# A change to a kernel

A Trainium2 kernel in raw Bass. Each change is traced through the code before it is run; then its result is given, and at the end why.

## The inputs

From the reference program:

~~~python
D_MODEL = 1024
BATCH = 1
SEQ = 512
DEPTH = 1
DEC_BATCH = 1
DEC_SEQ = 32
PAST_LEN = 128
CHUNK = 64
Q_BLOCK = 128
H_A = 8
DH_A = 64
WA = H_A * DH_A
H_B = 8
DK_B = 64
DV_B = 128
QK_B = H_B * DK_B
V_B = H_B * DV_B
CONV_W = 4
CONV_DIM = 2 * QK_B + V_B
N_GROUPS = 4
EXPERTS_PER_GROUP = 8
N_EXPERTS = N_GROUPS * EXPERTS_PER_GROUP
TOP_K = 2
D_EXPERT = 512
MOE_BLOCK = 128
EPS = 1e-6
IN_SPLITS = (WA, WA, WA, H_A, QK_B, QK_B, V_B, H_B, H_B, V_B, D_MODEL, D_MODEL)
D_IN = 3 * WA + H_A + 2 * QK_B + V_B + 2 * H_B + V_B + 2 * D_MODEL
kernel_name = "fox_gdn_hier_moe_streaming_step"
_drawn_inputs = setup_inputs
def setup_inputs(seed: int = 0) -> dict:
    key = jax.random.key(seed)
    ks = jax.random.split(key, 32)
    f32 = jnp.float32
    L = DEPTH
    def nrm(k, shape, scale):
        return jax.random.normal(k, shape, f32) * scale
    def gain(k, shape):
        return 1.0 + 0.05 * jax.random.normal(k, shape, f32)
    dt = jnp.exp(jax.random.uniform(ks[13], (L, H_B), f32, math.log(0.001), math.log(0.1)))
    return {
        "x_prompt": nrm(ks[0], (BATCH, SEQ, D_MODEL), 1.0),
        "x_sample": nrm(ks[1], (DEC_BATCH, DEC_SEQ, D_MODEL), 1.0),
        "cache_fox_k": nrm(ks[2], (L, DEC_BATCH, PAST_LEN, H_A, DH_A), 1.0),
        "cache_fox_v": nrm(ks[3], (L, DEC_BATCH, PAST_LEN, H_A, DH_A), 1.0),
        "cache_fox_logf": jax.nn.log_sigmoid(1.0 + jax.random.normal(ks[4], (L, DEC_BATCH, PAST_LEN, H_A), f32)),
        "state_gdn": nrm(ks[5], (L, DEC_BATCH, H_B, DK_B, DV_B), 0.1),
        "state_gdn_conv": nrm(ks[6], (L, DEC_BATCH, CONV_W - 1, CONV_DIM), 1.0),
        "g_mix": gain(ks[7], (L, D_MODEL)),
        "w_in": nrm(ks[8], (L, D_MODEL, D_IN), D_MODEL ** -0.5),
        "b_f": 1.0 + 0.1 * jax.random.normal(ks[9], (L, H_A), f32),
        "g_qnorm": gain(ks[10], (L, DH_A)),
        "g_knorm": gain(ks[11], (L, DH_A)),
        "w_conv": nrm(ks[12], (L, CONV_W, CONV_DIM), CONV_W ** -0.5),
        "a_log": jnp.log(jax.random.uniform(ks[14], (L, H_B), f32, 1.0, 16.0)),
        "dt_bias": dt + jnp.log(-jnp.expm1(-dt)),
        "g_onorm": gain(ks[15], (L, DV_B)),
        "b_gate": nrm(ks[16], (L, 2 * D_MODEL), 0.1),
        "w_br_a": nrm(ks[17], (L, WA, D_MODEL), WA ** -0.5),
        "w_br_b": nrm(ks[18], (L, V_B, D_MODEL), V_B ** -0.5),
        "w_out": nrm(ks[19], (L, D_MODEL, D_MODEL), D_MODEL ** -0.5),
        "g_ffn": gain(ks[20], (L, D_MODEL)),
        "w_grp": nrm(ks[21], (L, D_MODEL, N_GROUPS), D_MODEL ** -0.5),
        "b_grp": nrm(ks[22], (L, N_GROUPS), 0.01),
        "w_exp": nrm(ks[23], (L, D_MODEL, N_EXPERTS), D_MODEL ** -0.5),
        "b_exp": nrm(ks[24], (L, N_EXPERTS), 0.01),
        "w_e1": nrm(ks[25], (L, N_EXPERTS, D_MODEL, D_EXPERT), D_MODEL ** -0.5),
        "w_e3": nrm(ks[26], (L, N_EXPERTS, D_MODEL, D_EXPERT), D_MODEL ** -0.5),
        "w_e2": nrm(ks[27], (L, N_EXPERTS, D_EXPERT, D_MODEL), D_EXPERT ** -0.5),
    }
def setup_inputs(seed=0):
    import zlib
    import numpy as np
    out = dict(_drawn_inputs(seed))
    spreads = {}
    factors = {'b_grp': 2.777, 'b_exp': 4.275}
    for name, (base, spread) in spreads.items():
        noise = np.random.default_rng([zlib.crc32(name.encode()), seed]).standard_normal(out[name].shape)
        drawn = base * np.exp(spread * noise) if base else spread * noise
        out[name] = __import__('jax').numpy.asarray(drawn.astype(out[name].dtype))
    for name, factor in factors.items():
        out[name] = (out[name] * factor).astype(out[name].dtype)
    return out
~~~

## The kernel

This version passes the check below. Parts that the changes do not touch are left out, as marked.

~~~python
from contextlib import ExitStack
import concourse.bass as bass
from concourse import mybir
DT = mybir.dt
F32, F32R, I32, U32 = DT.float32, DT.float32r, DT.int32, DT.uint32
ALU = mybir.AluOpType
ACT = mybir.ActivationFunctionType
AX = mybir.AxisListType
D = 1024
KD = D // 128
NS, NP = 32, 512
NT = NS + NP
HALF = NT // 2
# ... lines 14 to 22 left out
SLOTS = 64
MORE = (2 * NT - 1) // SLOTS
NB = NE + MORE
RING = 3
# ... lines 27 to 37 left out
C_GB = C_GA + D
class Marks:
    def __init__(self, sem, names):
        self.sem, self.at, self.made = sem, {n: i + 1 for i, n in enumerate(names)}, 0
    def mark(self, ins, name):
        self.made += 1
        assert self.at[name] == self.made, (name, self.at[name], self.made)
        return ins.then_inc(self.sem, 1)
    def wait(self, eng, name):
        eng.wait_ge(self.sem, self.at[name])
class Chain:
    def __init__(self, eng, sem, start=0):
        self.eng, self.sem, self.n = eng, sem, start
# ... lines 51 to 54 left out
class Kernel:
# ... lines 56 to 59 left out
    def sb(self, name, shape, dt=F32, ctx=None):
        size = 4
        for n in shape[1:]:
            size *= n
        size = -(-size // 32) * 32
        at = -(-self.nc.sbuf_base // 32) * 32
        for a, b in sorted(self.live):
            if at + size <= a:
                break
            at = max(at, b)
        assert at + size <= self.nc.sbuf_top, (name, size, sorted(self.live))
        span = (at, at + size)
        self.live.append(span)
        (ctx or self.top).callback(self.live.remove, span)
        return self.nc.alloc_sbuf_tensor_at(name, shape, dt, offset=at)
    def sem(self, name, ctx=None):
        s = self.nc.alloc_semaphore(name=name)
        if ctx is None:
            self.stage_sems.append(s)
        return s
# ... lines 80 to 93 left out
def build(nc, ins, outs):
    k = Kernel(nc, ins, outs)
    k.chains = {}
    with k.top:
        for which in ("vector", "scalar"):
            k.chain(None, which)
        k.gathered = [k.sem(f"b_gathered{s}", k.top) for s in range(RING)]
# ... lines 101 to 103 left out
        k.table = nc.dram_tensor("token_rows", [NT + 1, D], F32).ap()
        k.yblk = nc.dram_tensor("expert_rows", [NB * SLOTS, D], F32).ap()
        k.x = k.sb("x_rows", [128, 5, D])
        mix = k.top.enter_context(ExitStack())
        with ExitStack() as mixer:
# ... lines 109 to 123 left out
            k.ybh = k.sb("yb_hi", [128, H, NT], F32R, mixer)
            k.ybl = k.sb("yb_lo", [128, H, NT], F32R, mixer)
            k.run(attention)
            k.mh = k.sb("mix_hi", [128, KD, NT], F32R, mix)
            k.ml = k.sb("mix_lo", [128, KD, NT], F32R, mix)
            k.run(gated_sum)
        with ExitStack() as k.experts, ExitStack() as k.rings, ExitStack() as k.routing:
# ... lines 131 to 140 left out
def start(k):
# ... lines 142 to 166 left out
    k.junk = k.sb("nt_sq", [128, D], F32, k.stage)
    stat = k.sb("nt_stat", [128, 3, 5], F32, k.stage)
    xn = k.sb("nt_xn", [128, 2, D], F32, k.stage)
    g_mix = k.sb("g_mix_rows", [128, D], F32, k.stage)
# ... lines 171 to 179 left out
    with nc.Block() as block:
# ... lines 181 to 243 left out
        def _(sp):
            for t, (c0, n) in enumerate(TILES):
                src = i["x_sample"][0] if t == 0 else i["x_prompt"][0, 128 * (t - 1):128 * t, :]
                sp.dma_start(k.x[0:n, t, :], src).then_inc(x_loaded[t], 16)
                if t == 0:
                    sp.dma_start(g_mix[:], i["g_mix"].broadcast_to([128, D])).then_inc(gain, 16)
# ... lines 250 to 273 left out
        def _(a):
            c = k.chain(a, "scalar")
            a.wait_ge(early, 1)
            for t, (c0, n) in enumerate(TILES):
                a.wait_ge(x_loaded[t], 16)
                c(nc.scalar.activation(junk[0:n, :], k.x[0:n, t, :], ACT.Square, accum_out=stat[0:n, 0, t:t + 1]))
                nc.scalar.activation(rt[0:n, t:t + 1], stat[0:n, 0, t:t + 1], ACT.Sqrt, bias=k.eps[0:n, :],
                                     scale=1.0 / D).then_inc(rms, 1)
# ... lines 282 to 307 left out
def mixer_tensors(k):
    ctx = k.mixer
    k.xhi = k.sb("xhi", [128, KD, NT], F32R, ctx)
    k.xlo = k.sb("xlo", [128, KD, NT], F32R, ctx)
    k.yb_ctx = ctx.enter_context(ExitStack())
    k.yb = k.sb("yb", [128, H, NT], F32, k.yb_ctx)
    k.smt = k.sb("small_rows", [128, 5, 96], F32, ctx)
class Stream:
    def __init__(self, k, name, chunks, ctx, emptier=None, raws=RAWS, sems=None):
# ... lines 317 to 331 left out
        before = sum(1 for j in range(c) if self.emptier[j] == self.emptier[c])
# ... lines 333 to 369 left out
def convolved_projections(k):
    nc = k.nc
    ctx = k.conv_ctx
    k.cT = k.sb("conv_out", [128, NCC, NT], F32, ctx)
    with ExitStack() as ctx:
        k.sT = k.sb("small_cols", [96, NT], F32, ctx)
        tmp = k.sb("small_tmp", [96, 2, NT], F32, ctx)
# ... lines 377 to 390 left out
        def silu(a, c):
            a.wait_ge(summed, c + 1)
            nc.scalar.activation(k.cT[:, c, 0:NS], acc[:, c % 2, 0:NS], ACT.Silu)
            nc.scalar.activation(k.cT[:, c, NS:NT], acc[:, c % 2, 3 + NS:W], ACT.Silu).then_inc(act_done, 1)
        with nc.Block() as block:
# ... lines 396 to 432 left out
            def _(a):
# ... lines 434 to 440 left out
                for c in range(NCC):
# ... lines 442 to 451 left out
                    nc.scalar.activation(cin[:, c % 2, 6 + HALF:6 + NT], s.bank(c + 1, 1)[:, 0:HALF], ACT.Copy)\
# ... lines 453 to 463 left out
            def _(v):
# ... lines 465 to 473 left out
                for c in range(NCC):
# ... lines 475 to 498 left out
                    nc.vector.tensor_copy(last3[:, 3:6, c], ci[:, 3 + NT:6 + NT]).then_inc(kept, 1)
# ... lines 500 to 503 left out
class Norms:
    def __init__(self, k, name, items, ctx):
        self.k, self.items = k, items
        self.sq = k.sb(name + "_sq", [128, 4, NT], F32, ctx)
        self.rt = k.sb(name + "_rt", [128, 4, NT], F32, ctx)
# ... lines 509 to 546 left out
def delta_net(k):
    nc = k.nc
    with ExitStack() as ctx:
        beta, G, nG, Gt, eG, egl, kf = (k.sb("g_" + n, [128, 5, H], F32, ctx)
                                        for n in ("beta", "cum", "ncum", "total", "exp", "exptot", "tail"))
        GT = k.sb("g_cols", [H, NT], F32, ctx)
# ... lines 553 to 566 left out
        with nc.Block() as block:
# ... lines 568 to 595 left out
            def _(v):
# ... lines 597 to 603 left out
                c(nc.vector.tensor_copy(GT[:, NS:NT], k.bank[4][0:H, 0:NP]))
                c(nc.vector.tensor_copy(smask[:], k.later_neg[0:NS, 0:NS].unsqueeze(1).broadcast_to([NS, 4, NS])))
                c(nc.vector.tensor_copy(GTh[:], GT[:, NS:NT]))
                nc.vector.tensor_tensor(GTl[:], GT[:, NS:NT], GTh[:].bitcast(F32), ALU.subtract)
# ... lines 608 to 653 left out
        m = {n: k.marks("g_" + n, names) for n, names in dict(
            scores=ra, kq=ra, low=ral, grown=[x for x in ral if x[1] > 0], xt=mid, wt=ra, vsum=rua, upd=rua, egp=R, vT=ra,
            dec=ra, lowc=[x for x in ral if x[1] > 0], xc=mid, wtc=ra, outc=ra, egx=R, vtok=ra,
            mt=ra, at=ra, inv=ral, vnew=rua, state=rua,
            ml=ral, qd=R).items()}
        dec, mt, at, P, X, Xt, wT, vt = (k.sb("g_" + n, [128, 2, 512], F32, ctx)
                                         for n in ("dec", "mt", "at", "low", "inv", "invT", "wT", "vt"))
# ... lines 661 to 666 left out
        with nc.Block() as block:
            @block.tensor
            def _(pe):
# ... lines 670 to 716 left out
                for r in R:
                    w = width(r)
                    for l in levels(r):
                        for a in A if l >= 2 else ():
                            m["inv"].wait(pe, (r, l - 1, a))
                            if l == 2:
                                m["at"].wait(pe, (r, a))
# ... lines 724 to 757 left out
                    for u in U:
# ... lines 759 to 775 left out
                        for a in A:
# ... lines 777 to 783 left out
                            nc.tensor.matmul(bank(a, 3)[:, o], vn[0:w, a, :], at[0:w, a, o], start=first, stop=True)
# ... lines 785 to 790 left out
            def _(s):
                def decay(r, a):
                    w = width(r)
                    m["scores"].wait(s, (r, a))
                    if r >= 1:
                        m["at"].wait(s, (r - 1, a))
# ... lines 797 to 802 left out
                for r in R:
# ... lines 804 to 828 left out
                    for a in A:
# ... lines 830 to 832 left out
                        else:
                            out, src = k.yb[:, 2 * (r - 1) + a, NS:NT], bank(a, 3)[:]
                        m["outc"].mark(nc.scalar.activation(out, src, ACT.Copy), (r, a))
            @block.vector
            def _(v):
# ... lines 838 to 848 left out
                for r in R:
                    w = width(r)
                    idb = k.ident[0:w, 0:w].unsqueeze(1).broadcast_to([w, 4, w])
                    for l in levels(r):
# ... lines 853 to 866 left out
                        for a in A if l == 0 else ():
                            m["kq"].wait(v, (r, a))
                            m["at"].mark(nc.vector.tensor_tensor(at[0:w, a, 0:4 * w], bank(a, 1)[0:w, 0:4 * w],
# ... lines 870 to 891 left out
            def _(g):
                for r in R:
                    w = width(r)
                    for l in levels(r):
                        if l == 2:
# ... lines 897 to 902 left out
                            else:
                                m["qd"].mark(nc.gpsimd.tensor_tensor(qd[:], k.cT[:, r - 1, NS:NT], egp[:], ALU.mult), r)
# ... lines 905 to 924 left out
def attention(k):
    nc = k.nc
    with ExitStack() as ctx:
        fT = k.sb("fox_cols", [128, 12, NT], F32, ctx)
        with ExitStack() as inner:
            zs = k.sb("z_silu", [128, 2, NT], F32, inner)
# ... lines 931 to 993 left out
        k.yah = k.sb("ya_hi", [128, 4, NT], F32R, k.mixer)
        k.yal = k.sb("ya_lo", [128, 4, NT], F32R, k.mixer)
# ... lines 996 to 1058 left out
def fox_heads(k, fT, vt, vp, kTs, ncT):
# ... lines 1060 to 1067 left out
    with ExitStack() as ctx:
# ... lines 1069 to 1072 left out
        zero = k.sb("f_zero", [128, D], F32, ctx)
# ... lines 1074 to 1081 left out
        with nc.Block() as block:
# ... lines 1083 to 1086 left out
            def _(sp):
                sp.wait_ge(zeroed, 1)
                sp.dma_start(k.table[NT:NT + 1, :], zero[0:1, :]).then_inc(filled, 16)
                for row in range(NE * SLOTS, NB * SLOTS, 128):
                    sp.dma_start(k.yblk[row:row + 128, :], zero[:]).then_inc(filled, 16)
                sp.wait_ge(filled, 16 * (1 + MORE * SLOTS // 128))
# ... lines 1093 to 1228 left out
def gated_sum(k):
    nc = k.nc
    mh, ml = k.mh, k.ml
    with ExitStack() as ctx:
        gate = k.sb("m_gate", [128, 2, NT], F32, ctx)
        part = k.sb("m_part", [128, 2, NT], F32, ctx)
# ... lines 1235 to 1358 left out
def expert_tensors(k):
    nc, ctx = k.nc, k.experts
    sem = lambda name: k.sem(name, ctx)
    k.w1, k.w3, k.w2 = [], [], []
    k.w1_loaded, k.w3_loaded, k.w2_loaded = ([sem(f"{w}_loaded{s}") for s in range(RING)] for w in ("w1", "w3", "w2"))
    for _ in range(RING - 1):
        weight_slot(k)
    k.router_loaded = sem("router_loaded")
    k.idx = k.sb("slot_token", [SLOTS, NB], I32, ctx)
# ... lines 1368 to 1372 left out
    k.gain = k.sb("g_ffn_rows", [128, D], F32, k.routing)
    k.wr = k.sb("w_router", [128, KD, GROUPS + NE], F32, k.routing)
    k.br = k.sb("b_router", [128, GROUPS + NE], F32, k.routing)
def load_router(k, sp):
    with k.nc.allow_non_contiguous_dma(reason="router columns"):
        for dst, src in ((k.gain[:], k.i["g_ffn"].broadcast_to([128, D])),
# ... lines 1379 to 1383 left out
def weight_slot(k):
# ... lines 1385 to 1387 left out
    k.w2.append(k.sb(f"e_w2_{s}", [128, FE // 128, D], F32, k.rings))
def expert_matrix(k, name, e):
    src = k.i[name]
    return src[0, e] if isinstance(e, int) else src[0, bass.ds(e, 1)].rearrange("o r n -> (o r) n")
def load_weights(k, sp, name, tiles, loaded, e, slot):
    src = expert_matrix(k, name, e).rearrange("(p k) n -> p (k n)", p=128)
    sp.dma_start(tiles[slot][:].rearrange("p k n -> p (k n)"), src).then_inc(loaded[slot], 16)
def load_up(k, sp, e, slot):
    load_weights(k, sp, "w_e1", k.w1, k.w1_loaded, e, slot)
    load_weights(k, sp, "w_e3", k.w3, k.w3_loaded, e, slot)
def load_down(k, sp, e, slot):
    src = expert_matrix(k, "w_e2", e).rearrange("(a p b) n -> p a (b n)", a=2, p=128)
    sp.dma_start(k.w2[slot][:].rearrange("p (a b) n -> p a (b n)", a=2), src).then_inc(k.w2_loaded[slot], 16)
def normalise_rows(k):
    nc = k.nc
    ctx = k.stage
    NL = GROUPS + NE
    stat = k.sb("r_stat", [128, 3, 5], F32, ctx)
    xn = [k.sb(f"r_xn{b}", [128, D], F32, ctx) for b in range(2)]
# ... lines 1407 to 1411 left out
    with nc.Block() as block:
        @block.sync
        def _(sp):
# ... lines 1415 to 1417 left out
            load_up(k, sp, RING - 1, RING - 1)
            load_down(k, sp, RING - 1, RING - 1)
            sp.wait_ge(stored[0], 48)
            sp.wait_ge(stored[1], 32)
        @block.scalar
        def _(a):
            c = k.chain(a, "scalar")
            for t, (c0, n) in enumerate(TILES):
                c(nc.scalar.activation(junk[0:n, :], k.x[0:n, t, :], ACT.Square, accum_out=stat[0:n, 0, t:t + 1]))
            for t, (c0, n) in enumerate(TILES):
                nc.scalar.activation(stat[0:n, 1, t:t + 1], stat[0:n, 0, t:t + 1], ACT.Sqrt, bias=k.eps[0:n, :],
                                     scale=1.0 / D).then_inc(rms, 1)
            for t, (c0, n) in enumerate(TILES):
                a.wait_ge(moved, t + 1)
                if t >= 2:
                    a.wait_ge(scored, t - 1)
                for b in range(2):
                    nc.scalar.activation(xT[:, t % 2, 4 * b:4 * b + 4, 0:n],
                                         k.bank[2 * (t % 2) + b][:, 0:4 * n].rearrange("p (k n) -> p k n", k=4),
                                         ACT.Copy).then_inc(turned, 1)
        @block.vector
        def _(v):
            c = k.chain(v, "vector")
            c(nc.vector.memset(k.lg[:], 0.0))
            v.wait_ge(k.router_loaded, 80)
            for t, (c0, n) in enumerate(TILES):
                v.wait_ge(rms, t + 1)
                c(nc.vector.reciprocal(stat[0:n, 2, t:t + 1], stat[0:n, 1, t:t + 1]))
                if t >= 2:
                    v.wait_ge(moved, t - 1)
                    v.wait_ge(stored[t % 2], 16 * (t // 2))
                nc.vector.scalar_tensor_tensor(out=xn[t % 2][0:n, :].rearrange("n (k p) -> n p k", k=KD),
                                               in0=k.x[0:n, t, :].rearrange("n (p k) -> n p k", k=KD),
                                               scalar=stat[0:n, 2, t:t + 1],
                                               in1=k.gain[0:n, :].rearrange("n (p k) -> n p k", k=KD),
                                               op0=ALU.mult, op1=ALU.mult).then_inc(normed, 1)
            for t, (c0, n) in enumerate(TILES):
                v.wait_ge(scored, t + 1)
                nc.vector.tensor_tensor(k.lg[0:n, t, :], k.bank[4 + t % 2][0:n, 0:NL], k.br[0:n, :], ALU.add)\
                    .then_inc(biased, 1)
        def score(pe, t):
            n = TILES[t][1]
            pe.wait_ge(turned, 2 * (t + 1))
            if t >= 2:
                pe.wait_ge(biased, t - 1)
            for d in range(KD):
                last = nc.tensor.matmul(k.bank[4 + t % 2][0:n, 0:NL], xT[:, t % 2, d, 0:n], k.wr[:, d, :],
                                        start=(d == 0), stop=(d == KD - 1))
            last.then_inc(scored, 1)
        @block.tensor
        def _(pe):
            pe.wait_ge(k.router_loaded, 80)
            for t, (c0, n) in enumerate(TILES):
                pe.wait_ge(normed, t + 1)
                if t >= 2:
                    pe.wait_ge(turned, 2 * (t - 1))
                for d in range(KD):
                    last = nc.tensor.transpose(k.bank[2 * (t % 2) + d // 4][:, (d % 4) * n:(d % 4) * n + n],
                                               xn[t % 2][0:n, 128 * d:128 * d + 128], k.ident[0:n, 0:n])
                last.then_inc(moved, 1)
                if t >= 1:
                    score(pe, t - 1)
            score(pe, 4)
def choose_experts(k):
    nc = k.nc
    ctx = k.stage
    V = nc.vector
    T = lambda name, *dims, dt=F32, p=128: k.sb("c_" + name, [p] + list(dims), dt, ctx)
    iN = T("iota_i", max(NB, SLOTS), dt=I32)
    iota = T("iota", max(NB, SLOTS))
    token_i, token, valid = T("token_i", 5, dt=I32), T("token", 5), T("valid", 5)
    g8, gm, gi, gf = T("g8", 5, 8), T("gmax", 5, 8), T("gidx", 5, 8, dt=U32), T("gsel", 5)
    goh, gd, ge, gs = T("goh", 5, GROUPS), T("gdiff", 5, GROUPS), T("gexp", 5, GROUPS), T("gsum", 5)
    em, em8, ei, ef = T("em", 5, NE), T("emax", 5, 8), T("eidx", 5, 8, dt=U32), T("esel", 5, 2)
    e2, wa = T("e2", 5), T("wa", 5)
    oh, both, pre, tmp = T("oh", 2, 5, NE), T("both", 5, NE), T("pre", 5, NE), T("tmp", 2, 5, NE)
    tot, ov, oi, ob = T("tot", NE), T("over", NE), T("cum", 2, NE), T("before", NE)
    run = T("run", 6, NE)
    rank, obr, q, s, blk, pos = T("rank", 2, 5), T("obr", 2, 5), T("q", 2, 5), T("s", 2, 5), T("blk", 2, 5), T("pos", 2, 5)
    more = T("more", 2, 5)
    further = -(-NT // SLOTS)
    full = T("full", further - 1)
    cmpt, cmpq = T("cmpt", NE, further - 1), T("cmpq", 10, further - 1)
    cmpj, ejf = T("cmpj", MORE, NE), T("ejf", MORE)
    r1, b1 = T("rank_oh", 10, SLOTS), T("blk_oh", 10, NB)
    made, diffs, exps, chosen, counted, coded, listed = (k.sem("c_" + n) for n in
                                                        ("made", "diffs", "exps", "chosen", "counted", "coded", "listed"))
    with nc.Block() as block:
        @block.gpsimd
        def _(g):
            g.iota(iN[:], pattern=[[1, max(NB, SLOTS)]], base=0, channel_multiplier=0).then_inc(made, 1)
            g.iota(token_i[:], pattern=[[128, 5]], base=NS - 128, channel_multiplier=1).then_inc(made, 1)
            g.wait_ge(made, 2)
            g.iota(token_i[:, 0:1], pattern=[[0, 1]], base=0, channel_multiplier=1).then_inc(made, 1)
        @block.scalar
        def _(a):
            a.wait_ge(diffs, 2)
            nc.scalar.activation(ge[:], gd[:], ACT.Exp).then_inc(exps, 1)
            nc.scalar.activation(e2[:], e2[:], ACT.Exp).then_inc(exps, 1)
        @block.tensor
        def _(pe):
            pe.wait_ge(chosen, 1)
            nc.tensor.matmul(k.bank[0][:, 0:5 * NE], k.striu[:], both[:].rearrange("p t e -> p (t e)"), start=True, stop=False)
            nc.tensor.matmul(k.bank[0][:, 0:5 * NE], k.ones[:], run[:, 0:5].rearrange("p t e -> p (t e)"), start=False, stop=True)
            nc.tensor.matmul(k.bank[1][:, 0:NE], k.ones[:], run[:, 5, :], start=True, stop=True).then_inc(counted, 1)
            pe.wait_ge(coded, 1)
            for j in range(10):
                last = nc.tensor.matmul(k.bank[2][0:SLOTS, 0:NB], r1[:, j, :], b1[:, j, :], start=(j == 0), stop=(j == 9))
            last.then_inc(listed, 1)
        @block.vector
        def _(v):
            c = k.chain(v, "vector")
            bc = lambda ap, n: ap.unsqueeze(2).broadcast_to([128, 5, n])
            c(V.memset(valid[:], 1.0))
            c(V.memset(valid[:, 0:1], 0.0))
            c(V.memset(valid[0:NS, 0:1], 1.0))
            c(V.memset(g8[:], NEG))
            v.wait_ge(made, 3)
            c(V.tensor_copy(iota[:], iN[:]))
            c(V.tensor_scalar(full[:], iota[:, 1:further], float(SLOTS), None, ALU.mult))
            c(V.tensor_copy(token[:], token_i[:]))
            c(V.tensor_copy(g8[:, :, 0:GROUPS], k.lg[:, :, 0:GROUPS]))
            for t in range(5):
                c(V.max(out=gm[:, t, :], in_=g8[:, t, :]))
                c(V.max_index(out=gi[:, t, :], in_max=gm[:, t, :], in_values=g8[:, t, :]))
            c(V.tensor_copy(gf[:], gi[:, :, 0]))
            V.tensor_tensor(gd[:], k.lg[:, :, 0:GROUPS], bc(gm[:, :, 0], GROUPS), ALU.subtract).then_inc(diffs, 1)
            c(V.tensor_tensor(goh[:], iota[:, 0:GROUPS].unsqueeze(1).broadcast_to([128, 5, GROUPS]), bc(gf[:], GROUPS),
                              ALU.is_equal))
            c(V.tensor_scalar(goh[:], goh[:], -NEG, NEG, ALU.mult, ALU.add))
            c(V.tensor_tensor(em[:].rearrange("p t (g e) -> p t g e", g=GROUPS),
                              k.lg[:, :, GROUPS:].rearrange("p t (g e) -> p t g e", g=GROUPS),
                              goh[:].unsqueeze(3).broadcast_to([128, 5, GROUPS, PER_GROUP]), ALU.add))
            for t in range(5):
                c(V.max(out=em8[:, t, :], in_=em[:, t, :]))
                c(V.max_index(out=ei[:, t, :], in_max=em8[:, t, :], in_values=em[:, t, :]))
            V.tensor_tensor(e2[:], em8[:, :, 1], em8[:, :, 0], ALU.subtract).then_inc(diffs, 1)
            c(V.tensor_copy(ef[:], ei[:, :, 0:2]))
            for j in range(2):
                c(V.tensor_tensor(oh[:, j], iota[:, 0:NE].unsqueeze(1).broadcast_to([128, 5, NE]), bc(ef[:, :, j], NE),
                                  ALU.is_equal))
                c(V.tensor_tensor(oh[:, j], oh[:, j], bc(valid[:], NE), ALU.mult))
            c(V.tensor_tensor(both[:], oh[:, 0], oh[:, 1], ALU.add))
            c(V.memset(run[:, 0, :], 0.0))
            for t in range(5):
                op = V.tensor_tensor(run[:, t + 1, :], run[:, t, :], both[:, t, :], ALU.add)
                if t < 4:
                    c(op)
            op.then_inc(chosen, 1)
            v.wait_ge(exps, 2)
            c(V.tensor_reduce(gs[:], ge[:], AX.X, ALU.add))
            c(V.tensor_scalar(wa[:], e2[:], 1.0, None, ALU.add))
            c(V.tensor_tensor(gs[:], gs[:], wa[:], ALU.mult))
            c(V.reciprocal(k.wt[:, :, 0], gs[:]))
            c(V.tensor_tensor(k.wt[:, :, 1], k.wt[:, :, 0], e2[:], ALU.mult))
            v.wait_ge(counted, 1)
            c(V.tensor_copy(pre[:].rearrange("p t e -> p (t e)"), k.bank[0][:, 0:5 * NE]))
            c(V.tensor_copy(tot[:], k.bank[1][:, 0:NE]))
            c(V.tensor_tensor(cmpt[:], tot[:].unsqueeze(2).broadcast_to([128, NE, further - 1]),
                              full[:].unsqueeze(1).broadcast_to([128, NE, further - 1]), ALU.is_gt))
            c(V.tensor_reduce(ov[:], cmpt[:], AX.X, ALU.add))
            c(V.tensor_copy(oi[:, 0], ov[:]))
            cur, step = 0, 1
            while step < NE:
                c(V.tensor_copy(oi[:, 1 - cur, 0:step], oi[:, cur, 0:step]))
                c(V.tensor_tensor(oi[:, 1 - cur, step:], oi[:, cur, step:], oi[:, cur, 0:NE - step], ALU.add))
                cur, step = 1 - cur, 2 * step
            c(V.tensor_tensor(ob[:], oi[:, cur], ov[:], ALU.subtract))
            c(V.tensor_tensor(tmp[:], oh[:], pre[:].unsqueeze(1).broadcast_to([128, 2, 5, NE]), ALU.mult))
            c(V.tensor_reduce(rank[:], tmp[:], AX.X, ALU.add))
            c(V.tensor_tensor(tmp[:].rearrange("p j t e -> p (j t) e"), oh[:].rearrange("p j t e -> p (j t) e"),
                              ob[:].unsqueeze(1).broadcast_to([128, 10, NE]), ALU.mult))
            c(V.tensor_reduce(obr[:], tmp[:], AX.X, ALU.add))
            c(V.tensor_tensor(cmpq[:], rank[:].rearrange("p j t -> p (j t)").unsqueeze(2).broadcast_to([128, 10, further - 1]),
                              full[:].unsqueeze(1).broadcast_to([128, 10, further - 1]), ALU.is_ge))
            c(V.tensor_reduce(q[:].rearrange("p j t -> p (j t)"), cmpq[:], AX.X, ALU.add))
            c(V.scalar_tensor_tensor(out=s[:], in0=q[:], scalar=-float(SLOTS), in1=rank[:], op0=ALU.mult, op1=ALU.add))
            c(V.scalar_tensor_tensor(out=blk[:], in0=q[:], scalar=NE - 1.0, in1=obr[:], op0=ALU.add, op1=ALU.add))
            c(V.tensor_scalar(more[:], q[:], 0.5, None, ALU.is_gt))
            est = ef[:].rearrange("p t j -> p j t")
            c(V.tensor_tensor(blk[:], blk[:], est, ALU.subtract))
            c(V.tensor_tensor(blk[:], blk[:], more[:], ALU.mult))
            c(V.tensor_tensor(blk[:], blk[:], est, ALU.add))
            c(V.scalar_tensor_tensor(out=pos[:], in0=blk[:], scalar=float(SLOTS), in1=s[:], op0=ALU.mult, op1=ALU.add))
            c(V.tensor_copy(k.row[:].rearrange("p t j -> p j t"), pos[:]))
            c(V.tensor_scalar(token[:], token[:], float(NT), None, ALU.subtract))
            c(V.tensor_tensor(token[:], token[:], valid[:], ALU.mult))
            col = lambda ap, n: ap.rearrange("p j t -> p (j t)").unsqueeze(2).broadcast_to([128, 10, n])
            row = lambda n: iota[:, 0:n].unsqueeze(1).broadcast_to([128, 10, n])
            V.tensor_tensor(r1[:], row(SLOTS), col(s[:], SLOTS), ALU.is_equal)
            c(V.tensor_tensor(b1[:], row(NB), col(blk[:], NB), ALU.is_equal))
            V.tensor_tensor(b1[:].rearrange("p (j t) b -> p j t b", j=2), b1[:].rearrange("p (j t) b -> p j t b", j=2),
                            token[:].unsqueeze(1).unsqueeze(3).broadcast_to([128, 2, 5, NB]), ALU.mult).then_inc(coded, 1)
            c(V.tensor_tensor(cmpj[:], oi[:, cur].unsqueeze(1).broadcast_to([128, MORE, NE]),
                              iota[:, 0:MORE].unsqueeze(2).broadcast_to([128, MORE, NE]), ALU.is_le))
            c(V.tensor_reduce(ejf[:], cmpj[:], AX.X, ALU.add))
            c(V.tensor_copy(k.eid[:], ejf[0:1, :]))
            c(V.tensor_copy(k.nmore[:], oi[0:1, cur, NE - 1:NE]))
            v.wait_ge(listed, 1)
            c(V.tensor_scalar(k.idx[:], k.bank[2][0:SLOTS, 0:NB], float(NT), None, ALU.add))
def expert_blocks(k):
    nc = k.nc
    FH, NF = FE // 2, FE // 128
    STEPS = NE // RING
    with ExitStack() as ctx:
        at = k.sb("b_index", [SLOTS, RING], I32, ctx)
        spare = k.sb("b_spare", [SLOTS, 2], F32, ctx)
        xg = k.sb("b_rows", [SLOTS, RING, D], F32, ctx)
        xT = k.sb("b_xT", [128, KD, SLOTS], F32, ctx)
        act = k.sb("b_silu", [128, FH], F32, ctx)
        hm = k.sb("b_hidden", [128, FH], F32, ctx)
        hT = k.sb("b_hiddenT", [128, 2, 128], F32, ctx)
        y = k.sb("b_y", [128, RING, D // 2], F32, ctx)
        names = ("index", "turned", "copied", "first", "up", "silu", "hidden", "hturned", "hcopied", "down", "out")
        index, turned, copied, first, up, silu, hidden, hturned, hcopied, down, out = (k.sem("b_" + n) for n in names)
        gathered = k.gathered
        stored = [k.sem(f"b_stored{s}") for s in range(RING)]
        lo, hi = slice(0, 64), slice(64, 128)
        sl = (lo, hi)
        def wait(eng, sem, value):
            if not isinstance(value, int) or value > 0:
                eng.wait_ge(sem, value)
        def fetch(g, b, slot, n, prev):
            wait(g, turned, prev + 1)
            nc.gpsimd.tensor_copy(at[:, slot:slot + 1], k.idx[:, bass.ds(b, 1)]).then_inc(index, 1)
# ... lines 1643 to 1650 stand in the diff
            wait(pe, copied, b)
            nc.tensor.matmul(k.bank[0][:, 0:64], xg[:, slot, 0:128], k.ident[0:64, 0:64], start=True, stop=True)
            for d in range(1, KD):
                last = nc.tensor.transpose(k.bank[0][:, 64 * d:64 * d + 64], xg[:, slot, 128 * d:128 * d + 128],
                                           k.ident[0:64, 0:64])
            last.then_inc(turned, 1)
            pe.wait_ge(copied, b + 1)
            wait(pe, hidden, b)
            for bank, w, loaded, made in ((1, k.w1, k.w1_loaded, first), (2, k.w3, k.w3_loaded, up)):
                pe.wait_ge(loaded[slot], 16 * n + 16)
                for d in range(KD):
                    for a in range(2):
                        last = nc.tensor.matmul(k.bank[bank][sl[a], 0:FH], xT[:, d, :], w[slot][:, d, FH * a:FH * a + FH],
                                                start=(d == 0), stop=(d == KD - 1))
                last.then_inc(made, 1)
            pe.wait_ge(hidden, b + 1)
            for c in range(2):
                last = nc.tensor.transpose(k.bank[3][:, 128 * c:128 * c + 128], hm[:, c:FH:2], k.ident[:])
            last.then_inc(hturned, 1)
            pe.wait_ge(hcopied, b + 1)
            pe.wait_ge(k.w2_loaded[slot], 16 * n + 16)
            wait(pe, out, b)
            for f in range(NF):
                for a in range(2):
                    last = nc.tensor.matmul(k.bank[4][sl[a], :], hT[:, f % 2, sl[f // 2]],
                                            k.w2[slot][:, f, 512 * a:512 * a + 512], start=(f == 0), stop=(f == NF - 1))
            last.then_inc(down, 1)
        def scalar_part(a, b, slot, n, prev):
            a.wait_ge(first, b + 1)
            wait(a, hidden, b)
            nc.scalar.activation(act[:], k.bank[1][:, 0:FH], ACT.Silu).then_inc(silu, 1)
            a.wait_ge(down, b + 1)
            wait(a, stored[slot], 32 * n)
            nc.scalar.activation(y[:, slot, :], k.bank[4][:], ACT.Copy).then_inc(out, 1)
            a.wait_ge(out, b + 1)
            for h in range(2):
                a.dma_start(k.yblk[bass.ds(b * SLOTS, SLOTS), 512 * h:512 * h + 512], y[sl[h], slot, :])\
                    .then_inc(stored[slot], 16)
        def vector_part(v, b, slot, n, prev):
            v.wait_ge(turned, b + 1)
            wait(v, up, b)
            nc.vector.tensor_copy(xT[:].rearrange("p k s -> p (k s)"), k.bank[0][:]).then_inc(copied, 1)
            v.wait_ge(silu, b + 1)
            v.wait_ge(up, b + 1)
            wait(v, hturned, b)
            nc.vector.tensor_tensor(hm[:], act[:], k.bank[2][:, 0:FH], ALU.mult).then_inc(hidden, 1)
            v.wait_ge(hturned, b + 1)
            wait(v, down, b)
            nc.vector.tensor_copy(hT[:].rearrange("p c s -> p (c s)"), k.bank[3][:, 0:256]).then_inc(hcopied, 1)
        def loads(sp, e, b, slot, prev):
            sp.wait_ge(first, prev + 1)
            load_weights(k, sp, "w_e1", k.w1, k.w1_loaded, e, slot)
            sp.wait_ge(up, prev + 1)
            load_weights(k, sp, "w_e3", k.w3, k.w3_loaded, e, slot)
            sp.wait_ge(down, prev + 1)
            load_down(k, sp, e, slot)
        def run_blocks(eng, part):
            for s in range(RING):
                part(eng, s, s, 0, s - RING)
            with eng.Fori(1, STEPS) as i:
                for s in range(RING):
                    part(eng, RING * i + s, s, i, RING * i + s - RING)
            for b in range(RING * STEPS, NE):
                part(eng, b, b % RING, b // RING, b - RING)
            n = eng.value_load(k.nmore[0:1, 0:1], min_val=0, max_val=MORE)
            with eng.If(n > 0):
                with eng.Fori(0, n) as j:
                    part(eng, j + NE, RING - 1, j + STEPS, j + NE - 1)
            return n
        with nc.Block() as block:
            @block.sync
            def _(sp):
                with sp.Fori(1, STEPS) as i:
                    for s in range(RING):
                        b = RING * i + s
                        loads(sp, b, b, s, b - RING)
                for b in range(RING * STEPS, NE):
                    loads(sp, b, b, b % RING, b - RING)
                n = sp.value_load(k.nmore[0:1, 0:1], min_val=0, max_val=MORE)
                with sp.If(n > 0):
                    with sp.Fori(0, n) as j:
                        e = sp.value_load(k.eid[0:1, bass.ds(j, 1)], min_val=0, max_val=NE - 1)
                        loads(sp, e, j + NE, RING - 1, j + NE - 1)
# ... lines 1734 to 1740 left out
            def _(a):
                n = run_blocks(a, scalar_part)
                for s in range(RING - 1):
                    a.wait_ge(stored[s], 32 * len(range(s, NE, RING)))
                a.wait_ge(stored[RING - 1], n * 32 + 32 * STEPS)
                nc.scalar.activation(spare[:, 1:2], k.one[0:SLOTS, :], ACT.Copy)
# ... lines 1747 to 1749 left out
def combine(k):
    nc = k.nc
    with ExitStack() as ctx:
        rows = k.sb("y_rows", [128, 10, D], F32, ctx)
# ... lines 1754 to 1757 left out
        with nc.Block() as block:
            @block.gpsimd
            def _(g):
                nc.gpsimd.tensor_copy(idx[:], k.row[:].rearrange("p t j -> p (t j)")).then_inc(ready, 1)
                g.wait_ge(ready, 1)
                for m in range(10):
                    n = TILES[m // 2][1]
                    g.indirect_dma_start(out=rows[0:n, m, :], out_offset=None, in_=k.yblk,
                                         in_offset=bass.IndirectOffsetOnAxis(ap=idx[0:n, m:m + 1], axis=0))\
# ... lines 1767 to 1791 left out
_OUTS = {"y_p": (1, NP, D), "y_s": (1, NS, D)}
# ... lines 1793 to 1810 left out
~~~

## The check

Each version is built for the chip and then run in the instruction-level simulator with its race detector on. The run must end, and the outputs must be finite and agree with the reference within bounds. A version can fail by a data race, a semaphore race, a deadlock, NaN or inf, wrong values, a read of memory that it has not written, or a refusal by the build. The simulator fills memory that was never written with NaN and refuses most reads of bytes that still belong to an earlier tile.

## Change 1, to the kernel above

~~~diff
--- before.py
+++ after.py
@@ -1643,8 +1643,8 @@
             g.wait_ge(index, b + 1)
             nc.gpsimd.tensor_tensor(spare[:, 0:1], k.one[0:SLOTS, :], k.one[0:SLOTS, :], ALU.add)
             g.indirect_dma_start(out=xg[:, slot, :], out_offset=None, in_=k.table,
-                                 in_offset=bass.IndirectOffsetOnAxis(ap=at[:, slot:slot + 1], axis=0))\
-                .then_inc(gathered[slot], 16)
+                                 in_offset=bass.IndirectOffsetOnAxis(ap=at[:, slot:slot + 1], axis=0),
+                                 bounds_check=NT - 1, oob_is_err=False).then_inc(gathered[slot], 16)
             g.wait_ge(gathered[slot], 16 * n + 16)
         def products(pe, b, slot, n, prev):
             pe.wait_ge(gathered[slot], 16 * n + 16)
~~~

### Trace

1. The diff has one hunk, in `fetch`. The indirect gather `k.table` -> `xg[:, slot, :]` gains `bounds_check=NT - 1, oob_is_err=False`, that is 543. The increment `gathered[slot]` by 16 is the same, now chained on the same line. Touched: `xg` (`b_rows`, [64, 3, 1024] F32, 12288 bytes per partition), `at`, the table rows and `gathered`. No new tensor and no new engine instruction.

2. Which indices reach the gather? `k.idx` is written by `V.tensor_scalar(k.idx[:], k.bank[2][0:SLOTS, 0:NB], float(NT), None, ALU.add)`. Bank 2 holds the sum of `r1 * b1`, where `b1` carries `token - NT`. A filled slot gets token - 544 + 544 = token, 0 to 543. A slot that no token fills gets 0 + 544 = 544. So every padding slot holds 544 and every real slot lies within 0..543.

3. What did 544 do before? `k.table` has NT + 1 = 545 rows, and `sp.dma_start(k.table[NT:NT + 1, :], zero[0:1, :])` puts zeros in row 544. Padding rows of `xg` were written with zeros. With the limit 543, index 544 is out of bounds, and `oob_is_err=False` makes that silent: the row is not transferred. No real token is lost, since 543 still passes.

4. How many rows are skipped? There are 544 * 2 = 1088 assignments over 32 experts, 34 on average, against 64 slots. Block 0 therefore leaves about 30 partitions of `xg[:, 0, :]` untouched, and blocks 1 and 2 likewise for slots 1 and 2. Blocks past the first `NE` run only for `nmore`.

5. Does any other printed line write `xg`? `fetch` is the only writer shown, and no memset of `xg` is visible; lines 1734 to 1740 are left out. On the first trip (b = 0, 1, 2; n = 0) the padding partitions hold whatever that SBUF address held. From b = 3 on they hold either the token rows of block b - 3 or the same leftovers.

6. Do the semaphores still add up? `pe.wait_ge(gathered[slot], 16 * n + 16)`: b = 0 waits 16, b = 3 waits 32, b = 29 (slot 2, n = 9) waits 160. The Trainium skill, "DMA: Bandwidth & Descriptors", says SWDGE has all 16 engines post their +1 whatever the transfer shape. It does not speak of skipped rows, but nothing here suggests a missing increment. No deadlock is seen.

7. Is the leftover harmless to real tokens? The d = 0 product is `nc.tensor.matmul(k.bank[0][:, 0:64], xg[:, slot, 0:128], k.ident[0:64, 0:64], ...)`, a true sum over all 64 partitions. A finite leftover times 0 adds 0, so real columns stay right. A NaN or inf in one padding row times 0 is NaN, and it spreads to all 64 columns of that chunk, then into the hidden rows and `y` of real tokens.

8. Would finite leftovers reach the output? `combine` gathers `k.yblk` only at `k.row`, which names real slots. Padding rows of `yblk` from these blocks are not gathered, so moderate finite leftovers would not change an output. Wrong finite values are not the likely failure.

9. What are the leftovers? `Kernel.sb` is first fit over `self.live`, with addresses reused from closed stages. `choose_experts` ran shortly before and its `c_` tensors are of stage lifetime, so `xg` may well lie over them. `c(V.memset(g8[:], NEG))` and `em`, which is logits plus NEG for every unchosen group, hold NEG. The value of `NEG` and the full layout are left out. If NEG is large like a mask value, `act` and bank 2 reach its magnitude and `ALU.mult` of the two overflows to inf in `hm`. `hm` is then turned by PE. If bytes were never written by any stage on some partitions, they are NaN.

10. Could it be a race? The index copy is awaited with `g.wait_ge(index, b + 1)`, and `xg` reuse by `wait(g, turned, prev + 1)`. Skipping rows adds no access. Earlier tensors at that address end in earlier Blocks. No race is seen.

11. Weighing: the certain fact is that about 30 rows per first-trip block are read by PE without this tensor being written. The result rests on the leftovers: NaN or overflow poisons real tokens through the identity matmul, while small finite ones would pass. A refusal of the read as unwritten is the near alternative. The forecast is NaN or inf, with real room for a pass if the reused bytes are tame.

Verdict before the run: it produces NaN or inf (chance of passing: 36 in 100).

### Result

The version produced NaN or inf.

~~~text
NonfiniteError: bank3 has 6180 nonfinite elements, 18.85986328125%
~~~

## Trying a fix

Step 9 found it: `bank3` is where PE turns `hm`, and 6180 of 128 * 256 elements is the 18.85986328125% reported, likely products overflowing on first-trip padding rows. The repair here gives each ring slot of `xg` zeros before its first gather.

~~~diff
--- before.py
+++ after.py
@@ -1633,4 +1633,5 @@
         gathered = k.gathered
         stored = [k.sem(f"b_stored{s}") for s in range(RING)]
+        cleared = k.sem("b_cleared")
         lo, hi = slice(0, 64), slice(64, 128)
         sl = (lo, hi)
@@ -1641,4 +1642,7 @@
             wait(g, turned, prev + 1)
             nc.gpsimd.tensor_copy(at[:, slot:slot + 1], k.idx[:, bass.ds(b, 1)]).then_inc(index, 1)
+            if isinstance(b, int) and b < RING:
+                nc.gpsimd.memset(xg[:, slot, :], 0.0).then_inc(cleared, 1)
+                g.wait_ge(cleared, b + 1)
             g.wait_ge(index, b + 1)
             nc.gpsimd.tensor_tensor(spare[:, 0:1], k.one[0:SLOTS, :], k.one[0:SLOTS, :], ALU.add)
~~~

Each slot is zeroed once, and `cleared` holds its first gather until the zeros have landed, so skipped rows read 0. Later skips find zeros or finite token rows, which `combine` never collects. PE is ordered behind the memset through `gathered`. No SBUF is added; one semaphore is, and its handling in left-out stage code is the main risk, beside the unseen caller of `fetch`. The counts 1, 2, 3 fit blocks 0 to 2, so a pass is likely. Chance of passing: 88 in 100.

The patched version passed the check.

The run confirms that zeroed ring slots end the failure with the bounds check and silent skip kept; the patched version was not run on a chip. This cures the fault: PE now reads defined rows. What old bytes lay there, and that the left-out caller passes integer `b` on the first trip, were guesses, and the pass fits the second.

## Why change 1 failed

A gather that skips an index leaves its destination row as it was, so that row needs contents from elsewhere that the later products can take. Here every empty slot of `k.idx` holds 544. What protected `xg` before the change was the zero row stored by `sp.dma_start(k.table[NT:NT + 1, :], zero[0:1, :])`, which the limit `NT - 1` excludes.

Chip, not run: unclear. Overflow confined to padding tokens would not be gathered, but a NaN among the leftovers would enter real tokens through the first `nc.tensor.matmul(..., k.ident[0:64, 0:64], ...)`.

The trace in hindsight. The forecast was right. Step 9 decided it: its chain ends in the bank that the message names. It rested on an unprinted `NEG` and layout, so the source of the bytes stays a guess.

Step 11 is false in "NaN or overflow poisons real tokens through the identity matmul", as far as overflow goes: that arises in `hm`, after that product, and in the bank 4 product each token's `hT` column feeds only its own output row. The turn of `hm` did not spread it over whole rows of bank 3 either, since 6180 is not a multiple of 128. Only a NaN or inf already in `xg` takes the identity path of step 7, and no run shows that.

The result settles that the old bytes were not tame, so no left-out line had made them safe. Step 5 is too narrow in "either the token rows of block b - 3 or the same leftovers": a row that block b - 3 skipped too can hold a token row of an older block, and the extra blocks all reuse slot `RING - 1`, so from the second one on the block before in that slot is b - 1.

To carry over. When a gather is changed to skip out-of-range indices silently, check whether any index really lies past the limit and who wrote the destination rows it will leave, since those rows keep old bytes: these may be NaN or inf, and a later product of two values from them can overflow even when the rows are finite.
